# A change to a kernel

A Trainium2 kernel in Tile for eight cores. Each change is traced through the code before it is run; then its result is given, and at the end why.

## The inputs

From the reference program:

~~~python
D_MODEL = 1024
BATCH = 1
SEQ = 2048
DEPTH = 1
CHUNK = 64
Q_BLOCK = 128
HEAD_DIM = 64
D_MIX = D_MODEL
A_HEADS = 8
A_WIDTH = A_HEADS * HEAD_DIM
A_KV_DIM = HEAD_DIM
IDX_HEADS = 4
IDX_DIM = 64
TOPK_MAX = 256
B_HEADS = 8
B_KV_HEADS = 2
B_GROUP = B_HEADS // B_KV_HEADS
B_WIDTH = B_HEADS * HEAD_DIM
WINDOW = 128
WIN_CHUNKS = WINDOW // CHUNK
N_ALIBI = A_HEADS + B_HEADS
ALPHA = (2 * DEPTH) ** 0.25
BETA = (8 * DEPTH) ** -0.25
LN_EPS = 1e-5
SPLITS = (A_WIDTH, A_KV_DIM, A_KV_DIM, A_WIDTH, IDX_HEADS * IDX_DIM, IDX_DIM, IDX_HEADS,
          B_WIDTH, B_KV_HEADS * HEAD_DIM, B_KV_HEADS * HEAD_DIM, B_WIDTH)
IN_COLS = sum(SPLITS)
V_SLICES = (2, 9)
kernel_name = "hybrid_dsa_swa_sink_deepnorm"
_drawn_inputs = setup_float32
def setup_float32(seed: int = 0) -> dict:
    key = jax.random.key(0)
    k_x, k_in, k_out, k_sink, k_g, k_b = jax.random.split(key, 6)
    x = jax.random.normal(k_x, (BATCH, SEQ, D_MODEL), jnp.float32)
    col_scale = np.concatenate([np.full((s,), BETA if i in V_SLICES else 1.0, np.float32)
                                for i, s in enumerate(SPLITS)])
    w_in = (jax.random.normal(k_in, (DEPTH, D_MODEL, IN_COLS), jnp.float32)
            * (D_MODEL ** -0.5) * jnp.asarray(col_scale))
    w_out = jax.random.normal(k_out, (DEPTH, D_MIX, D_MODEL), jnp.float32) * (D_MIX ** -0.5) * BETA
    sinks = jax.random.normal(k_sink, (DEPTH, B_HEADS), jnp.float32) * 0.5
    ln_g = 1.0 + 0.02 * jax.random.normal(k_g, (DEPTH, D_MODEL), jnp.float32)
    ln_b = 0.02 * jax.random.normal(k_b, (DEPTH, D_MODEL), jnp.float32)
    return {"x": x, "w_in": w_in, "w_out": w_out, "sinks": sinks, "ln_g": ln_g, "ln_b": ln_b}
def setup_float32(seed=0):
    import zlib
    import numpy as np
    out = dict(_drawn_inputs(seed))
    spreads = {}
    factors = {}
    for name, (base, spread) in spreads.items():
        noise = np.random.default_rng([zlib.crc32(name.encode()), seed]).standard_normal(out[name].shape)
        drawn = base * np.exp(spread * noise) if base else spread * noise
        out[name] = __import__('jax').numpy.asarray(drawn.astype(out[name].dtype))
    for name, factor in factors.items():
        out[name] = (out[name] * factor).astype(out[name].dtype)
    return out
def setup_inputs():
    return {k: jnp.asarray(v).astype(jnp.bfloat16) for k, v in setup_float32(0).items()}
~~~

## The kernel

This version passes the check below. Parts that the changes do not touch are left out, as marked.

~~~python
import math
from statistics import NormalDist
import numpy as np
import ml_dtypes
import concourse.bass as bass
import concourse.tile as tile
from concourse import mybir
from concourse.kernels.custom_comms.mesh import tile_mesh_einops_device
from concourse.libnrt import PhysicalAddress, get_dma_mask_from_physical
from concourse.replica_groups import logical_to_physical_core_id
BF = mybir.dt.bfloat16
F32 = mybir.dt.float32
ACTF = mybir.ActivationFunctionType
ALU = mybir.AluOpType
AX = mybir.AxisListType
bf = ml_dtypes.bfloat16
GROUP = [list(range(8))]
NP = 8
PEN = 2.0 ** 60
CLIP = 0.75
DELTA = 4.0
EPSZ = 2.0 ** -100
SLOPES = np.array([2.0 ** (-8.0 * (i + 1) / 16) for i in range(16)], dtype=np.float32)
SLA, SLB = SLOPES[0::2], SLOPES[1::2]
ALPHA = float(2 ** 0.25)
NEG = -1e18
HO = [0, 2, 4, 6, 1, 3, 5, 7]
def input_shard_spec():
    return {}
def split3(v):
    h = v.astype(bf)
    m = (v - h.astype(np.float32)).astype(bf)
    l = (v - h.astype(np.float32) - m.astype(np.float32)).astype(bf)
    return h, m, l
def host_consts():
    ident = np.eye(128, dtype=np.float32)
# ... lines 37 to 91 left out
    tie = np.zeros((18, 2048), np.float32)
    tie[0] = -((s + 1) // 128 * 128)
    tie[1] = -((s + 1) % 128)
# ... lines 95 to 109 left out
    sm = np.tile(np.array([1, -1, 0, 1, 2, 3, 4, 5, 6, 7, 8], np.float32)[None], (128, 1))
    return dict(ident=ident.astype(bf), perm=perm.astype(bf), alq=alq.reshape(8, 8, 2048).astype(bf), alk=alk.astype(bf),
                e2=e2.reshape(8, 128, 128).astype(bf), eb=eb.reshape(8, 128, 64).astype(bf),
                vis=vis, tab=tab.reshape(128, 16), tie=tie.astype(bf), tsel=tsel.astype(bf), hide=hide.reshape(128, 512).astype(bf), sm=sm,
                tq=tq, ebl=ebl, pos=s.astype(np.float32)[None])
def kernel(tc, ins, outs):
    nc = tc.nc
    C = {k: nc.inline_tensor(v, name="cst_" + k) for k, v in host_consts().items()}
# ... lines 118 to 121 left out
    SYNC = mybir.DependencyInfo(mybir.DependencyClass.Sync, mybir.DependencyReason.DATA)
# ... lines 123 to 130 left out
    ):
        def psa():
            return PSA.tile([128, 512], F32, name="ps")
        def psl():
            return PSL.tile([128, 2, 512], F32, name="pl")
        def psbf():
            t = PSA.tile([128, 512], F32, name="ps")
            return t[:].bitcast(BF).rearrange("p (k c) -> p k c", k=8)
        wv = w_in.rearrange("(k p) c -> p k c", p=128)
        early = P.tile([128, 7168], BF, name="early")
        xk = early[:, 0:2048].rearrange("p (a d) -> p a d", a=2)
        def loadw(name, c0, n, o=None):
            if o is None:
                tl = P.tile([128, 8, n], BF, name=name)[:]
            else:
                tl = early[:, o:o + 8 * n].rearrange("p (k c) -> p k c", k=8)
            return tl, nc.sync.dma_start(out=tl, in_=wv[:, :, c0:c0 + n])
        ident = P.tile([128, 128], BF, name="ident")
        perm = P.tile([128, 128], BF, name="perm")
# ... lines 150 to 155 left out
        xq = P.tile([128, 2, 1024], BF, name="xq")
# ... lines 157 to 160 left out
        e2 = P.tile([128, 8, 16], BF, name="e2")
        eb = P.tile([128, 64], BF, name="eb")
        qa = P.tile([128, 8, 256], BF, name="qa")
        R1 = P.tile([128, 8, 2, 256], BF, name="R1")
        nc.sync.dma_start(out=R1[64:72, :, 1, :], in_=C["alk"].rearrange("a (r c) -> a r c", r=8))
        nc.sync.dma_start(out=qa[64:72, :, :], in_=C["alq"][bass.ds(pid, 1), :, :].rearrange("o a (h q) -> (o a) h q", h=8))
        big = {0: P.tile([128, 4096], BF, name="big0"), 1: P.tile([128, 4096], BF, name="big1"),
               2: P.tile([128, 8192], BF, name="big2")}
        WOFF = {0: (0, 0), 1476: (1, 0), 640: (2, 0), 2244: (2, 4096)}
        bulk = []
        def loadbig(c0):
            u, o = WOFF[c0]
            v = big[u][:, o:o + 4096].rearrange("p (k c) -> p k c", k=8)
            bulk.append(nc.sync.dma_start(out=v, in_=wv[:, :, c0:c0 + 512]))
            return v
# ... lines 176 to 179 left out
        w_qb = loadbig(1476)
        bulk.append(nc.sync.dma_start(out=e2[:], in_=C["e2"][bass.ds(pid, 1), :, :].rearrange("o p (h c) -> (o p) h c", h=8)))
        bulk.append(nc.sync.dma_start(out=eb[:], in_=C["eb"][bass.ds(pid, 1), :, :].rearrange("o p c -> (o p) c")))
        hide = P.tile([128, 4, 128], BF, name="hide")
        bulk.append(nc.sync.dma_start(out=hide[:], in_=C["hide"].rearrange("p (a q) -> p a q", a=4)))
        tq = P.tile([128, 2], F32, name="tq")
        bulk.append(nc.sync.dma_start(out=tq[:], in_=C["tq"][bass.ds(pid, 1), :, :].rearrange("o p c -> (o p) c")))
        ebl = P.tile([64, 128], F32, name="ebl")
        bulk.append(nc.sync.dma_start(out=ebl[:], in_=C["ebl"][bass.ds(pid, 1), :, :].rearrange("o p c -> (o p) c")))
        wo = P.tile([128, 8, 1024], BF, name="wo")
        bulk.append(nc.sync.dma_start(out=wo[:, 0:4, :], in_=w_out[0:512, :].rearrange("(k p) c -> p k c", p=128)))
        bulk.append(nc.sync.dma_start(out=wo[:, 4:8, :], in_=w_out[512:1024, :].rearrange("(k p) c -> p k c", p=128)))
        lg = P.tile([128, 1024], BF, name="lg")
        lb = P.tile([128, 1024], BF, name="lb")
        bulk.append(nc.sync.dma_start(out=lg[:], in_=ins["ln_g"][0:1, :].broadcast_to([128, 1024])))
        bulk.append(nc.sync.dma_start(out=lb[:], in_=ins["ln_b"][0:1, :].broadcast_to([128, 1024])))
        vis = P.tile([128, 16], F32, name="vis")
        nc.gpsimd.dma_start(out=vis[:], in_=C["vis"][:, :])
        tab = P.tile([128, 8, 2], F32, name="tab")
        nc.gpsimd.dma_start(out=tab[:], in_=C["tab"].rearrange("p (c t) -> p c t", t=2))
        sm = P.tile([128, 11], F32, name="sm")
        nc.gpsimd.dma_start(out=sm[:], in_=C["sm"][:, :])
        tsel = P.tile([128, 128], BF, name="tsel")
        nc.vector.memset(tsel[:], 0.0)
        nc.gpsimd.dma_start(out=tsel[0:18, :], in_=C["tsel"][:, :])
        tie = P.tile([128, 2048], BF, name="tie")
        nc.vector.memset(tie[:], 0.0)
        nc.gpsimd.dma_start(out=tie[0:18, :], in_=C["tie"][:, :])
        sk = P.tile([128, 4], BF, name="sk")
        for u in range(2):
            nc.gpsimd.dma_start(out=sk[64 * u:64 * u + 64, :], in_=ins["sinks"][0:1, u::2].broadcast_to([64, 4]))
        Z = P.tile([128, 2, 5], F32, name="Z")
        skc = P.tile([128, 4], F32, name="skc")
        skn = P.tile([128, 4], F32, name="skn")
        onef = P.tile([128, 1], F32, name="onef")
# ... lines 215 to 222 left out
        warm = P.tile([128, 1], F32, name="warm")
        nc.gpsimd.memset(warm[:], 0.0)
        nc.scalar.activation(warm[:], warm[:], ACTF.Silu)
        fuel = P.tile([128, 512], BF, name="fuel")
        nc.vector.memset(fuel[:], 0.0)
        def keep_warm(n, ps):
            for _ in range(n):
                nc.tensor.matmul(ps, lhsT=fuel[:, 0:128], rhs=fuel[:], start=True, stop=True)
        keep_warm(10, psa()[:])
        xkT = early[:, 2048:4096].rearrange("p (k c) -> p k c", k=8)
        xqT = P.tile([128, 8, 256], BF, name="xqT")
        def xpose(src, dst, idn):
            for t in range(2):
                pt = psbf()
                for k in range(8):
                    nc.tensor.transpose(pt[:, k, :], src[:, t, 128 * k:128 * k + 128], idn[:])
                if t == 0:
                    nc.vector.tensor_copy(dst[:, :, 0:128], pt)
                else:
                    nc.vector.tensor_copy(dst[:, 0:4, 128:256], pt[:, 0:4, :])
                    nc.scalar.copy(dst[:, 4:8, 128:256], pt[:, 4:8, :])
        def projT(ps, lhs, rhs):
            for k in range(8):
                nc.tensor.matmul(ps, lhsT=lhs(k), rhs=rhs[:, k, :], start=(k == 0), stop=(k == 7))
        xpose(xk, xkT, ident)
        S1 = P.tile([64, 2, 256], BF, name="S1")
# ... lines 249 to 253 left out
        S2 = P.tile([128, 648], BF, name="S2")
        R2 = P.tile([128, 8, 648], BF, name="R2")
        with tc.collective(replica_groups=GROUP, shared_outs=[R1[0:64]], sems=1) as cg:
# ... lines 257 to 262 left out
            qi = P.tile([128, 4, 256], BF, name="qi")
            nc.gpsimd.memset(qi[64:128], 0.0)
            wi = P.tile([128, 2, 4], F32, name="wi")
            dg = P.tile([128, 2, 4, 128], BF, name="dg")
            for t in (1, 0):
# ... lines 268 to 272 left out
                for h in range(4):
                    eng = nc.vector if t == 1 else nc.gpsimd
                    dgi = eng.tensor_scalar(dg[:, t, h, :], ident[:], wi[:, t, h:h + 1], None, ALU.mult)
                    if t == 1 and h == 0:
                        tc.add_manual_dep(first_bulk.ins, dgi.ins.name, SYNC, reason="behind the first exchange")
            xqTa = P.tile([128, 16, 16, 8], BF, name="xqTa")
# ... lines 279 to 301 left out
        def exchange2():
            with tc.collective(replica_groups=GROUP, shared_outs=[R2[:]], sems=1) as cg:
                n2 = cg.remote_dma_broadcast_einops(R2[:], S2[:], remote_sem=cg.sems[0], repeat="R p f -> S p R f")
                cg.wait_inc(cg.sems[0], n2, acquire=[R2[:]])
        def va_blk(b):
            o = 256 + 196 * (b % 2)
            return R2[:, b // 2, o:o + 65]
        def vb_blk(c0, kv):
            o = 256 + 196 * (c0 % 2) + 65 + 64 * kv
            return R2[:, c0 // 2, o:o + 64]
        NK = [1024, 2048]
        Sc = [P.tile([128, NK[t]], F32, name="Sc%d" % t) for t in range(2)]
        bs = P.tile([128, 2, 2, 6], F32, name="bs")
        def score_dots(t, sc):
            R = W.tile([128, 4, 512], BF, name="R")
# ... lines 317 to 328 left out
        def score_sum(t, sc, R):
# ... lines 330 to 339 left out
            if sc <= t:
                nc.vector.bn_stats(bs[:, t, sc, :], ps[:])
        def proj_qa(po):
            for m in range(4):
                projT(po[:, m // 2, 256 * (m % 2):256 * (m % 2) + 256], lambda k: w_qa[:, k, 128 * m:128 * m + 128], xqT)
        def evict_qa(po, u, v, eng):
            eng(qa[0:64, 4 * u + 2 * v:4 * u + 2 * v + 2, :], po[64 * u:64 * u + 64, v].rearrange("p (b q) -> p b q", b=2), 0.125)
        qb = P.tile([128, 32, 2, 4, 8], BF, name="qb")
        nc.gpsimd.memset(qb[0:64, :, 1], 0.0)
        nc.gpsimd.memset(qb[64:128, :, 0], 0.0)
        def wide():
            return PSO.tile([128, 2, 512], F32, name="O")
        def proj_qb():
            po = wide()
            proj_heads(po, w_qb)
            return po
        def proj_heads(po, w):
            for m in range(4):
                projT(po[:, m // 2, 256 * (m % 2):256 * (m % 2) + 256], lambda k: w[:, k, 128 * m:128 * m + 128], xqA)
        def evict_qb(po, kv, u, eng):
            eng(qb[64 * kv:64 * kv + 64, :, kv, u::2, :].rearrange("p c m i -> p m c i"),
                po[64 * u:64 * u + 64, kv, :].rearrange("p (m c i) -> p m c i", m=2, i=8), 0.125)
        gA = P.tile([128, 2, 512], BF, name="gA")
        gB = P.tile([128, 4, 256], BF, name="gB")
        silus = []
        def proj_ga():
            po = wide()
            for t in range(2):
                for k in range(8):
                    nc.tensor.matmul(po[:, t, :], lhsT=xqT[:, k, 128 * t:128 * t + 128], rhs=w_ga[:, k, :],
                                     start=(k == 0), stop=(k == 7))
            return po
        def silu(dst, po):
            silus.append(nc.scalar.activation(dst[:].rearrange("p a b -> p (a b)"), po[:].rearrange("p a b -> p (a b)"), ACTF.Silu))
        def cs(n):
            return n
        Pb = P.tile([128, 32, 64], BF, name="Pb")
        ones = P.tile([128, 64], BF, name="ones")
        nc.gpsimd.memset(ones[:], 1.0)
        vbS = P.tile([128, 16, 128], BF, name="vbS")
        def shift_vb():
            for a in range(2):
                o = 256 + 196 * a + 65
                nc.sync.dma_start(out=vbS[64:128].rearrange("p (r a) d -> p a r d", a=2)[:, a],
                                    in_=R2[0:64, :, o:o + 128])
            nc.gpsimd.memset(vbS[0:64, 0, :], 0.0)
            nc.sync.dma_start(out=vbS[0:64].rearrange("p (r a) d -> p a r d", a=2)[:, 1],
                                in_=R2[64:128, :, 256 + 65:256 + 65 + 128])
            nc.sync.dma_start(out=vbS[0:64].rearrange("p (r a) d -> p a r d", a=2)[:, 0, 1:8],
                                in_=R2[64:128, 0:7, 452 + 65:452 + 65 + 128])
        yB = P.tile([128, 32, 4, 8], BF, name="yB")
        es = P.tile([128, 4, 8], F32, name="es")
        def window_logits(g):
            ps = psa()
            for u in range(8):
                n = 8 * g + u
                c = cs(n)
                if c == 0:
                    nc.tensor.matmul(ps[:, 64 * u:64 * u + 64], lhsT=R2[:, 0, 0:128], rhs=qb[:, n],
                                     start=True, stop=True)
                    continue
                s0 = 64 * (c - 1)
                r0, o0 = s0 // 256, s0 % 256
                if o0 + 128 <= 256:
                    nc.tensor.matmul(ps[:, 64 * u:64 * u + 64], lhsT=R2[:, r0, o0:o0 + 128], rhs=qb[:, n],
                                     start=True, stop=True)
                else:
                    nc.tensor.matmul(ps[0:64, 64 * u:64 * u + 64], lhsT=R2[:, r0, 192:256], rhs=qb[:, n],
                                     start=True, stop=True)
                    nc.tensor.matmul(ps[64:128, 64 * u:64 * u + 64], lhsT=R2[:, r0 + 1, 0:64], rhs=qb[:, n],
                                     start=True, stop=True)
            return ps
        def window_exp(g, ps):
            pe_ = W.tile([128, 8, 64], BF, name="pe_")
            nc.scalar.activation(pe_[:].rearrange("p a b -> p (a b)"), ps[:], ACTF.Exp)
            return pe_
        def window_mult(g, pe_):
            nc.vector.tensor_tensor(Pb[:, 8 * g:8 * g + 8, :], pe_[:], eb[:].unsqueeze(1).broadcast_to([128, 8, 64]),
                                    ALU.mult)
            if g == 0:
                nc.vector.memset(Pb[0:64, 0, :], 0.0)
                nc.vector.tensor_tensor(Pb[64:128, 0, :], pe0[64:128, :], eb[64:128, :], ALU.mult)
        def window_first():
            ps0 = wide()[:, 0, :]
            nc.tensor.matmul(ps0[64:128, 0:64], lhsT=R2[:, 0, 0:64], rhs=qb[:, 0], start=True, stop=True)
            return ps0
        pe0 = P.tile([128, 64], BF, name="pe0")
        def window_first_exp(ps0):
            nc.scalar.activation(pe0[64:128, :], ps0[64:128, 0:64], ACTF.Exp)
        def window_sums(g, po, pl):
            for u in range(16):
                n = 16 * g + u
                c = cs(n)
                for kv in range(2):
                    if c % 2 == 1:
                        vv = vb_blk((c - 1) // 2, kv)
                    else:
                        vv = vbS[:, c // 2, 64 * kv:64 * kv + 64]
                    for w in range(2):
                        nc.tensor.matmul(po[64 * w:64 * w + 64, 32 * u + 16 * kv:32 * u + 16 * kv + 16], lhsT=vv,
                                         rhs=Pb[:, n, 32 * kv:32 * kv + 32].rearrange("p (m w i) -> p w m i", w=2, i=8)[:, w],
                                         start=True, stop=True, skip_group_check=True)
            for w in range(2):
                nc.tensor.matmul(pl[64 * w:64 * w + 64, :], lhsT=ones[:],
                                 rhs=Pb[:, 16 * g:16 * g + 16, :].rearrange("p n (m w i) -> p w n m i", w=2, i=8)[:, w],
                                 start=True, stop=True, skip_group_check=True)
            ls = W1.tile([128, 16, 4, 8], F32, name="ls")
            rc = W1.tile([128, 512], F32, name="rc")
            return po, pl, ls, rc
        wsum = [P.tile([128, 1], F32, name="wsum%d" % t) for t in range(2)]
        def window_ls(w, t):
            nc.vector.scalar_tensor_tensor(w[2][:].rearrange("p c j i -> p c (j i)"), w[1].rearrange("p (c s) -> p c s", c=16), 0.0,
                                           es[:].rearrange("p j i -> p (j i)").unsqueeze(1).broadcast_to([128, 16, 32]), ALU.add, ALU.add,
                                           accum_out=wsum[t][:])
            nc.gpsimd.tensor_scalar(Z[:, t, 3:4], wsum[t][:], 1e19, None, ALU.is_gt)
        def window_recip(w):
            rc = w[3]
            after_table(nc.scalar.activation(rc[:], w[2][:].rearrange("p c j i -> p (c j i)"), ACTF.Ln))
            nc.scalar.activation(rc[:], rc[:], ACTF.Exp, scale=-1.0)
        def window_out(g, w):
            tmp = W1.tile([128, 512], F32, name="tmp")
            nc.vector.scalar_tensor_tensor(tmp[:], w[0], 1.0 / ALPHA, w[3][:], ALU.mult, ALU.mult)
            nc.gpsimd.tensor_tensor(yB[:, 16 * g:16 * g + 16],
                                    tmp[:].rearrange("p (c j i) -> p c j i", j=4, i=8),
                                    gB[:, :, 128 * g:128 * g + 128].rearrange("p j (c i) -> p c j i", i=8), ALU.mult)
        PB = [P.tile([128, 7168], BF, name="early"), P.tile([128, 4096], BF, name="big0"),
              P.tile([128, 4096], BF, name="big1"), P.tile([128, 8192], BF, name="big2")]
        NQ = [[128 - 16 * max(0, b - 8 * t) for b in range(8 * t + 8)] for t in range(2)]
# ... lines 468 to 475 left out
        def Pv(t, b):
            u, o = off[t, b]
            return PB[u][:, o:o + 8 * NQ[t][b]].rearrange("p (h q) -> p h q", h=8)
        def attn_logits(t, b, masked):
            nq = NQ[t][b]
            ps2 = psl()
            for g in range(2):
                lv = ps2[:, g, 0:4 * nq].rearrange("p (h q) -> p h q", h=4)
                nc.tensor.matmul(lv, lhsT=R1[0:72, b // 2, 1, 128 * (b % 2):128 * (b % 2) + 128],
                                 rhs=qa[0:72, 4 * g:4 * g + 4, 128 * t:128 * t + nq], start=True, stop=not masked)
                if masked:
                    nc.tensor.matmul(lv, lhsT=sel[t][:, 128 * b:128 * b + 128], rhs=hide[:, :, 0:nq], start=False, stop=True)
            return ps2
        def attn_exp(t, b, ps2):
            nq = NQ[t][b]
            nc.scalar.activation(Pv(t, b).rearrange("p (g h) q -> p g (h q)", g=2), ps2[:, :, 0:4 * nq], ACTF.Exp)
            if b >= 8 * t:
                nc.gpsimd.tensor_tensor(Pv(t, b)[:, :, nq - 16:nq], Pv(t, b)[:, :, nq - 16:nq], e2[:], ALU.mult)
        I32 = mybir.dt.int32
        junkd = P.tile([128, 1024], BF, name="junkd")
        junka = P.tile([128, 2048], BF, name="junka")
        zc = P.tile([128, 4], F32, name="zc")
# ... lines 498 to 500 left out
        V = nc.vector
        TT = V.tensor_tensor
        def st(name, shape, dt=F32):
            return P.tile([128] + shape, dt, name=name)[:]
        X = [st("X%d" % u, [2, 2]) for u in range(2)]
        PZ = st("PZ", [2, 2])
        LH, SB, HL = st("LH", [2, 2]), st("SB", [2, 2]), st("HL", [2, 2])
        E = st("E", [2, 2])
# ... lines 509 to 517 left out
        def count(x_):
            nc.scalar.activation(junka[:], Sc[1][:], ACTF.Sign, bias=x_[:, 0, 1:2], scale=-1.0, accum_out=cS)
            V.tensor_scalar(junkd[:], Sc[0][:], x_[:, 0, 0:1], None, ALU.is_ge, ALU.add, accum_out=cA)
        def b2(m):
            return m.unsqueeze(1).broadcast_to([128, 2, 2])
# ... lines 523 to 544 left out
        def count_act(dst, src, u, t):
            nc.scalar.activation(junka[:, 0:1024], src, ACTF.Sign, bias=(zc[:, 0:1], tab[:, 7, t:t + 1])[u], scale=-1.0, accum_out=dst)
        def zeros_b():
            count_act(cz[0], Sc[1][:, 0:1024], 0, 1)
            count_act(cz[1], Sc[1][:, 0:1024], 1, 1)
        def zeros_a():
            count_act(cz[4], Sc[0][:], 0, 0)
            count_act(cz[5], Sc[0][:], 1, 0)
        def zeros_last():
            count_act(cz[2], Sc[1][:, 1024:2048], 0, 1)
            V.tensor_scalar(junkd[:], Sc[1][:, 1024:2048], tab[:, 7, 1:2], None, ALU.is_ge, ALU.add, accum_out=cz[3])
        def zeros_early():
            for u, pt in enumerate((X[1], PZ)):
                V.scalar_tensor_tensor(pt[:, 1, 0:1], cz[4 + u], -0.5, tab[:, 6, 0:1], ALU.mult, ALU.add)
                V.scalar_tensor_tensor(pt[:, 1, 1:2], cz[u], -0.5, tab[:, 6, 1:2], ALU.mult, ALU.add)
        def search_init(lin, x0):
            V.scalar_tensor_tensor(PZ[:, 1, 1:2], cz[3], -512.0, PZ[:, 1, 1:2], ALU.add, ALU.add)
            V.scalar_tensor_tensor(X[1][:, 1, 1:2], cz[2], -0.5, X[1][:, 1, 1:2], ALU.mult, ALU.add)
            V.tensor_scalar(nm, PZ[:, 1, :], 0.0, None, ALU.is_le)
            V.tensor_scalar(pm, X[1][:, 1, :], 0.0, None, ALU.is_gt)
            V.copy_predicated(X[0][:, 0, :], nm, x0[:, 1, :])
            V.copy_predicated(X[0][:, 0, :], pm, x0[:, 0, :])
        def search_bracket(lin):
            V.copy_predicated(LH[:, 0, :], pm, X[1][:, 0, :])
            V.copy_predicated(LH[:, 1, :], pm, lin[:, 1, :])
            V.copy_predicated(LH[:, 0, :], nm, lin[:, 2, :])
            V.copy_predicated(LH[:, 1, :], nm, PZ[:, 0, :])
            V.copy_predicated(X[1], b2(nm), PZ)
            V.tensor_scalar(SB, LH, CLIP, None, ALU.mult)
        def remember(x_):
            TT(e_, x_[:, 1, :], x_[:, 1, :], ALU.mult)
            V.tensor_scalar(m3, e_, 16.0, None, ALU.is_le)
            V.copy_predicated(E, b2(m3), x_)
        def search_pass(it, bg):
            G = nc.gpsimd if it > 0 else V
            x_, xp = X[it % 2], X[(it + 1) % 2]
            f, fp = x_[:, 1, :], xp[:, 1, :]
            last = it == NP - 1
            count(x_)
            if it == 0:
                search_bracket(sst[0])
            else:
                if not last:
                    G.tensor_scalar(x75, xp[:, 0, :], CLIP, None, ALU.mult)
                    G.tensor_scalar(m2[:, 0, :], fp, 0.0, None, ALU.is_gt)
                    G.tensor_scalar(m2[:, 1, :], fp, 0.0, None, ALU.is_le)
                G.tensor_tensor(e_, fp, fp, ALU.mult)
                G.tensor_scalar(m3, e_, 16.0, None, ALU.is_le)
            if not last:
                G.tensor_tensor(t_, fp, tab[:, 4, :], ALU.subtract)
                G.tensor_tensor(w_, x_[:, 0, :], xp[:, 0, :], ALU.subtract)
                G.tensor_scalar(sg_, w_, 0.0, 2 * DELTA, ALU.is_gt, ALU.mult)
                G.tensor_tensor(kd, t_, sg_, ALU.add)
                G.tensor_scalar(x25, x_[:, 0, :], 1.0 - CLIP, None, ALU.mult)
                if it > 0:
                    V.copy_predicated(SB, m2, b2(x75))
                G.tensor_tensor(HL, SB, b2(x25), ALU.add)
            bg()
            if it > 0:
                V.copy_predicated(E, b2(m3), xp)
            def diff(t, raw, sc):
                c = slice(t, t + 1)
                if not last:
                    V.scalar_tensor_tensor(d_[t], raw, -sc, kd[:, c], ALU.mult, ALU.add)
                V.scalar_tensor_tensor(f[:, c], raw, sc, tab[:, 3, c], ALU.mult, ALU.add)
            def ratio(t):
                V.reciprocal(d_[t], d_[t])
                TT(p_[t], f[:, t:t + 1], w_[:, t:t + 1], ALU.mult)
            def step(t):
                V.scalar_tensor_tensor(p_[t], p_[t], d_[t], x_[:, 0, t:t + 1], ALU.mult, ALU.add)
            def clip(t):
                V.tensor_scalar(xp[:, 0, t:t + 1], p_[t], HL[:, 0, t:t + 1], HL[:, 1, t:t + 1], ALU.max, ALU.min)
            diff(0, cA, 1.0)
            if last:
                diff(1, cS, -0.5)
                remember(x_)
            else:
                ratio(0)
                diff(1, cS, -0.5)
                step(0)
                ratio(1)
                step(1)
                clip(1)
                clip(0)
        sel = [P.tile([128, NK[t]], BF, name="sel%d" % t) for t in range(2)]
        NM = 7
        mT = P.tile([128, NM, 128], BF, name="mT")
        Wt = [P.tile([128, NK[t]], F32, name="Wt%d" % t) for t in range(2)]
        cat = P.tile([128, 2, 9], F32, name="cat")
        nE = st("nE", [2])
        c16 = P.tile([128, 16], F32, name="c16")
        def pen(h):
            sl = slice(1024 * h, 1024 * h + 1024)
            nc.scalar.activation(Wt[1][:, sl], Sc[1][:, sl], ACTF.Relu, bias=nE[:, 1:2], scale=PEN)
        jj, sb = st("jj", [2]), st("sb", [2])
        def search_check():
            nc.gpsimd.tensor_scalar(jj, E[:, 1, :], -1.0, 4.25, ALU.mult, ALU.add)
            nc.gpsimd.tensor_scalar(jj, jj, 12582912.0, -12582912.0, ALU.add, ALU.add)
            nc.gpsimd.tensor_tensor(sb, E[:, 1, :], E[:, 1, :], ALU.mult)
            nc.gpsimd.tensor_scalar(sb, sb, 16.0, None, ALU.is_gt)
            nc.gpsimd.tensor_tensor(sb, sb, tab[:, 5, :], ALU.mult)
            nc.gpsimd.tensor_scalar(Z[:, :, 2], sb, 0.0, 1.0, ALU.max, ALU.min)
        def extract_T(t):
            V.tensor_copy(cat[:, t, 0:1], E[:, 0, t:t + 1])
            T, o9 = st("T%d" % t, [1]), st("o9%d" % t, [9])
            V.scalar_tensor_tensor(o9, sm[:, 2:11], jj[:, t:t + 1], cat[:, t, :], ALU.is_equal, ALU.mult, accum_out=T)
            TT(T, T, tab[:, 5, t:t + 1], ALU.min)
            for u in range(t + 1):
                sl = slice(1024 * u, 1024 * u + 1024)
                V.tensor_scalar(sel[t][:, sl], Sc[t][:, sl], T, None, ALU.is_lt)
        def mask_T():
            pt = psl()[:, 0, :].bitcast(BF).rearrange("p (k c) -> p k c", k=8)
            for b in range(NM):
                nc.tensor.transpose(pt[:, b, :], sel[1][:, 128 * b:128 * b + 128], ident[:])
            V.tensor_scalar(mT[:], pt[:, 0:NM, :], -1.0, 1.0, ALU.mult, ALU.add)
        def attn_mult(b):
            TT(Pv(1, b), Pv(1, b), mT[:, b, :].unsqueeze(1).broadcast_to([128, 8, 128]), ALU.mult)
        def attn_pv(t, O, b, start, stop):
            nq = NQ[t][b]
            for p_, h in enumerate(HO):
                nc.tensor.matmul(O[h // 4][0:nq, 65 * (h % 4):65 * (h % 4) + 65], lhsT=Pv(t, b)[:, p_, :],
                                 rhs=va_blk(b), start=(start and h % 4 == 0), stop=stop,
                                 skip_group_check=True)
        every = [[[nc.dram_tensor("every%d%d%d" % (e, t, u), [16, 7, 8, 512], BF) for u in range(2)] for t in range(2)] for e in range(2)]
        lc = [P.tile([128, 8], F32, name="lc%d" % t) for t in range(2)]
        junk4 = P.tile([128, 4], F32, name="junk4")
        def normalise(t, O):
            ygs = []
            rl = W.tile([128, 8], F32, name="rl")
            Ovs = [O[g][:, 0:260].rearrange("p (h e) -> p h e", e=65) for g in range(2)]
            for g in range(2):
                V.tensor_scalar(lc[t][:, 4 * g:4 * g + 4], Ovs[g][:, :, 64], 1e-30, 1e30, ALU.max, ALU.min)
            V.reciprocal(rl[:], lc[t][:])
            for g in range(2):
                ya = W1.tile([128, 4, 64], F32, name="ya%d" % g)
                yg = W.tile([128, 256], BF, name="yg%d" % g)
                TT(ya[:], Ovs[g][:, :, 0:64], rl[:, 4 * g:4 * g + 4].unsqueeze(2).broadcast_to([128, 4, 64]), ALU.mult)
                V.scalar_tensor_tensor(yg[:], ya[:].rearrange("p h e -> p (h e)"), 1.0 / ALPHA,
                                       gA[:, t, 256 * g:256 * g + 256], ALU.mult, ALU.mult)
                ygs.append(yg)
            for g in range(2):
                V.scalar_tensor_tensor(junk4[:], Ovs[g][:, :, 64], 0.0, lc[t][:, 4 * g:4 * g + 4], ALU.add, ALU.not_equal,
                                       accum_out=Z[:, t, g:g + 1])
            return ygs
        bad = P.tile([16, 4], F32, name="bad")
        bads = P.tile([16, 8, 4], F32, name="bads")
        flag = P.tile([16, 1], I32, name="flag")
        ones16 = P.tile([128, 16], F32, name="ones16")
        nc.gpsimd.memset(ones16[:], 1.0)
        nc.gpsimd.memset(bad[:], 0.0)
        def share_flag(O, cc):
            ps = O[0][0:16, 300:310]
            nc.tensor.matmul(ps, lhsT=ones16[:], rhs=Z[:].rearrange("p t c -> p (t c)"), start=True, stop=True, skip_group_check=True)
            V.reduce_max(bad[:, 0:1], ps, axis=AX.X)
            return cc.remote_dma_broadcast_einops(bads[:], bad[:], remote_sem=cc.sems[4], repeat="R p f -> S p R f")
        def any_flag(n, cc):
            cc.wait_inc(cc.sems[4], n, acquire=[bads[:]])
            V.reduce_max(flag[:], bads[:].rearrange("p r c -> p (r c)"), axis=AX.X)
            return nc.values_load(flag[0:1, 0:1], engines=[ENG.PE, ENG.DVE, ENG.Activation, ENG.Pool])
        def recompute(t, po, Op, S_):
# ... lines 705 to 711 left out
            skb, skf = W1.tile([64, 1], BF, name="skb"), W1.tile([64, 1], F32, name="skf")
# ... lines 713 to 717 left out
            mw, lw, ew = (W1.tile([64, 4], F32, name=n) for n in ("mw", "lw", "ew"))
            tr_ = S_[:, 1, :].bitcast(BF).rearrange("p (k c) -> p k c", c=64)
            def b4(v):
                return v[:].unsqueeze(2).broadcast_to([64, 4, 128])
# ... lines 722 to 752 left out
            D = Wt[0][:] if t == 0 else Sc[1][:]
            L = Wt[1][:, 0:nk]
# ... lines 755 to 758 left out
            PT = PB[0][:, 2048:2048 + nk].rearrange("p (b q) -> p b q", q=128)
            ygs = [W.tile([128, 256], BF, name="yg%d" % g) for g in range(2)]
            mx, l1 = W1.tile([128, 1], F32, name="mx"), W1.tile([128, 1], F32, name="l1")
# ... lines 762 to 784 left out
            out_second(po, out_transpose(ygs, S_))
        def out_first(t, po):
            for n2 in range(2):
                sl = slice(512 * n2, 512 * n2 + 512)
                nc.tensor.matmul(po[n2], lhsT=ident[:], rhs=xq[:, t, sl], start=True, stop=False)
                for k in range(4):
                    nc.tensor.matmul(po[n2], lhsT=yBT[t][:, k, :], rhs=wo[:, 4 + k, sl], start=False, stop=False)
        def out_transpose(ygs, pl):
            pts, yTs = [], []
            for g in range(2):
                pt = pl[:, g, :].bitcast(BF).rearrange("p (k c) -> p k c", k=8)
                for k in range(2):
                    nc.tensor.transpose(pt[:, k, :], ygs[g][:, 128 * k:128 * k + 128], perm[:])
                pts.append(pt)
            for g in range(2):
                yT = W1.tile([128, 2, 128], BF, name="yT%d" % g)
                nc.scalar.copy(yT[:], pts[g][:, 0:2, :])
                yTs.append(yT)
            return yTs
        def out_second(po, yTs):
            for g in range(2):
                for n2 in range(2):
                    for k in range(2):
                        nc.tensor.matmul(po[n2], lhsT=yTs[g][:, k, :], rhs=wo[:, 2 * g + k, 512 * n2:512 * n2 + 512],
                                         start=False, stop=(g == 1 and k == 1))
        def layer_norm(t, po):
            sd = W.tile([128, 2, 6], F32, name="sd")
            for n2 in range(2):
                V.bn_stats(sd[:, n2, :], po[n2])
            mv = W.tile([128, 2], F32, name="mv")
            V.bn_aggr(mv[:], sd[:])
            rs = W.tile([128, 1], F32, name="rs")
            after_table(nc.scalar.activation(rs[:], mv[:, 1:2], ACTF.Ln, bias=zc[:, 3:4]))
            nc.scalar.activation(rs[:], rs[:], ACTF.Exp, scale=-0.5)
            nm = W.tile([128, 1], F32, name="nm")
            V.scalar_tensor_tensor(nm[:], mv[:, 0:1], -1.0, rs[:], ALU.mult, ALU.mult)
            yn = [W1.tile([128, 512], BF, name="yn%d" % u) for u in range(2)]
            yo = [W.tile([128, 512], BF, name="yo%d" % u) for u in range(2)]
            for n2 in range(2):
                sl = slice(512 * n2, 512 * n2 + 512)
                nc.scalar.activation(yn[n2][:], po[n2], ACTF.Identity, bias=nm[:], scale=rs[:])
                TT(yn[n2][:], yn[n2][:], lg[:, sl], ALU.mult)
                TT(yo[n2][:], yn[n2][:], lb[:, sl], ALU.add)
            return yo
        def ship(t, yo, cc, again=None):
            for arm in tc.SwitchCoreId([mybir.EngineType.Pool] + ([mybir.EngineType.SP] if again is None else []), n=512):
                if again is None:
                    send(t, yo, cc, arm, every[0], 0)
                else:
                    with tc.If(again > 0):
                        for v in range(2):
                            send(v, yo[v], cc, arm, every[1], 5)
        def send(t, yo, cc, arm, ev, s0):
            q = nc.gpsimd if s0 else nc.sync
            rank = arm.logical % 8
# ... lines 840 to 842 left out
            if rank == 0:
                if t == 0 and s0 == 0:
                    cc.wait_entry_barrier(synchronizes=[e[:, :, :, :] for x_ in every for ee in x_ for e in ee])
                for u in range(2):
                    q.dma_start(out=ov[t, :, :, 0, 512 * u:512 * u + 512], in_=yo[u][:])
                for u in range(2):
                    cc.wait_inc(cc.sems[s0 + 2 * t + u], sum(m.bit_count() for m in masks[1:]), acquire=[ev[t][u][:, :, :, :]])
                    q.dma_start(out=oh[t, :, 8:64, 512 * u:512 * u + 512], in_=ev[t][u].rearrange("c r i d -> c (r i) d"))
            else:
# ... lines 852 to 855 left out
        yBT = [P.tile([128, 4, 128], BF, name="yBT%d" % t) for t in range(2)]
        def wfin(t):
            nc.gpsimd.tensor_copy(yBT[t][:].rearrange("p j (c i) -> p j c i", i=8),
                                  yB[:, 16 * t:16 * t + 16].rearrange("p c j i -> p j c i"))
        ENG = mybir.EngineType
        NOSYNC = mybir.DependencyInfo(mybir.DependencyClass.NoSync, mybir.DependencyReason.DATA)
        table = []
        def load_table():
            p = nc.scalar.preload_act_table_set("natural_log_exp_and_others")
            for i in silus:
                tc.add_manual_dep(p.ins, i.ins.name, NOSYNC, reason="tables")
            table.append(p)
        def after_table(i):
            tc.add_manual_dep(i.ins, table[0].ins.name, NOSYNC, reason="tables")
        with tc.manual_schedule(engines={ENG.PE, ENG.DVE, ENG.Activation}):
            order = [(1, 0), (1, 1), (0, 0), (0, 1), (1, 2), (1, 3)]
            Rs, L, S, WL = {}, {}, {}, {}
            for n, (t, sc) in enumerate(order):
                Rs[n], f = score_dots(t, sc)
                if n == 0:
                    for d in bulk:
                        tc.add_manual_dep(d.ins, f.ins.name, SYNC, reason="bulk loads behind the first exchange")
# ... lines 878 to 888 left out
            exchange2()
            shift_vb()
            zeros_early()
            gb_ = psl()
            proj_heads(gb_, w_gb)
            S["q"] = psl()
            proj_heads(S["q"], w_qb)
            ga_ = proj_ga()
            search_init(*sst)
            def before(it):
                if it == 1:
                    S["qa"] = psl()
                    proj_qa(S["qa"])
                elif it == 3:
                    WL[0] = window_logits(0)
                    WL[1] = window_logits(1)
                    WL["f"] = window_first()
                elif it == 6:
                    L[0] = attn_logits(1, 0, False)
                    L[1] = attn_logits(1, 1, False)
            mul, mulv = nc.scalar.mul, V.tensor_scalar_mul
            PW = {}
            def acts(it):
                if it == 0:
                    silu(gB, gb_)
                elif it == 1:
                    evict_qb(S["q"], 1, 0, mul)
                    evict_qb(S["q"], 1, 1, mul)
                elif it == 2:
                    silu(gA, ga_)
                    load_table()
                elif it == 3:
                    PW[0] = window_exp(0, WL[0])
                    WL[2] = window_logits(2)
                    window_first_exp(WL["f"])
                    PW[1] = window_exp(1, WL[1])
                    WL[3] = window_logits(3)
                elif it == 4:
                    PW[2] = window_exp(2, WL[2])
                    PW[3] = window_exp(3, WL[3])
                    after_table(nc.scalar.activation(es[:], skc[:].unsqueeze(2).broadcast_to([128, 4, 8]), ACTF.Exp))
                    ww = wide()
                    S["w"] = window_sums(0, ww[:, 0, :], ww[:, 1, :])
                elif it == 5:
                    evict_qa(S["qa"], 0, 0, mul)
                    evict_qa(S["qa"], 0, 1, mul)
                    S["w1"] = window_sums(1, psa()[:], psa()[:])
                elif it == 6:
                    window_recip(S["w"])
                    attn_exp(1, 0, L[0])
                    L[2] = attn_logits(1, 2, False)
                elif it == 7:
                    attn_exp(1, 1, L[1])
                    L[3] = attn_logits(1, 3, False)
                    ww = wide()
                    S["po"] = [ww[:, 0, :], ww[:, 1, :]]
                    out_first(0, S["po"])
            def dves(it):
                if it == 1:
                    evict_qb(S["q"], 0, 0, mulv)
                elif it == 2:
                    evict_qb(S["q"], 0, 1, mulv)
                elif it == 3:
                    evict_qa(S["qa"], 1, 0, mulv)
                elif it == 4:
                    window_mult(0, PW[0])
                    window_mult(1, PW[1])
                elif it == 5:
                    window_mult(2, PW[2])
                    window_mult(3, PW[3])
                    evict_qa(S["qa"], 1, 1, mulv)
                elif it == 6:
                    window_ls(S["w"], 0)
                elif it == 7:
                    window_out(0, S["w"])
                    wfin(0)
                    window_ls(S["w1"], 1)
            for it in range(NP):
                before(it)
                search_pass(it, lambda: dves(it))
# ... lines 969 to 973 left out
            search_check()
            TT(Wt[0][:], Sc[0][:], Wt[0][:], ALU.add)
            for h in (1, 0):
                sl = slice(1024 * h, 1024 * h + 1024)
                nc.gpsimd.tensor_tensor(Wt[1][:, sl], Sc[1][:, sl], Wt[1][:, sl], ALU.subtract)
            window_recip(S["w1"])
            V.max(cat[:, 0, 1:9], Wt[0][:])
            keep_warm(4, S["w1"][1])
            for b in range(2, NM):
                attn_exp(1, b, L[b])
                if b + 2 < NM:
                    L[b + 2] = attn_logits(1, b + 2, False)
            extract_T(0)
            V.max(c16[:, 8:16], Wt[1][:, 1024:2048])
            window_out(1, S["w1"])
            wfin(1)
            V.max(c16[:, 0:8], Wt[1][:, 0:1024])
            V.max(cat[:, 1, 1:9], c16[:])
            extract_T(1)
            O = [psa()[:], psa()[:]]
            def masked(t, b):
                attn_exp(t, b, attn_logits(t, b, True))
            masked(0, 0)
            masked(0, 1)
            for b in range(2, 8):
                masked(0, b)
                attn_pv(0, O, b - 2, b == 2, False)
            mask_T()
            attn_pv(0, O, 6, False, False)
            attn_pv(0, O, 7, False, True)
            yg = normalise(0, O)
            with tc.collective(replica_groups=GROUP, shared_outs=[e[:, :, :, :] for x_ in every for ee in x_ for e in ee] + [bads[:]], sems=9) as cc:
                masked(1, 7)
                masked(1, 8)
                for b in range(NM):
                    attn_mult(b)
                yT = out_transpose(yg, psl())
                masked(1, 9)
                masked(1, 10)
                out_second(S["po"], yT)
                O = [psa()[:], psa()[:]]
                seq = [0, 7, 1, 8, 2, 9, 3, 10, 4, 11, 5, 12, 6, 13, 14, 15]
                done = 0
                for b in range(11, 16):
                    masked(1, b)
                    for c in seq[done:done + 2]:
                        attn_pv(1, O, c, c == 0, False)
                    done += 2
                yo = layer_norm(0, S["po"])
                ship(0, yo, cc)
                po = [psl()[:, 0, :], psl()[:, 0, :]]
                out_first(1, po)
                for c in seq[done:]:
                    attn_pv(1, O, c, False, c == 15)
                tr = wide()
                yg = normalise(1, O)
                keep_warm(2, tr[:, 0, :])
                yT = out_transpose(yg, wide())
                nf = share_flag(O, cc)
                out_second(po, yT)
                yo = layer_norm(1, po)
                ship(1, yo, cc)
                again = any_flag(nf, cc)
                yo2 = [[PB[1][:, 1024 * t + 512 * u:1024 * t + 512 * u + 512] for u in range(2)] for t in range(2)]
                with tc.If(again > 0):
                    Op, S_ = psa(), wide()
                    for t in range(2):
                        po = [psl()[:, 0, :], psl()[:, 0, :]]
                        recompute(t, po, Op[:], S_)
                        for u, y in enumerate(layer_norm(t, po)):
                            V.tensor_copy(yo2[t][u][:], y[:])
                ship(2, yo2, cc, again)
~~~

## The check

Each version is built for the chip and then run in the instruction-level simulator with its race detector on. The run must end, and the outputs must be finite and agree with the reference within bounds. A version can fail by a data race, a semaphore race, a deadlock, NaN or inf, wrong values, a read of memory that it has not written, or a refusal by the build. The simulator fills memory that was never written with NaN and refuses most reads of bytes that still belong to an earlier tile. Tile gives a tile its slot at its first write; tiles of one tag take their slots in the order in which the code first writes them, while other ready work may be reordered; a deadlock over slots is found when the kernel is built.

## Change 1, to the kernel above

~~~diff
--- before.py
+++ after.py
@@ -420,7 +420,7 @@
                 nc.vector.memset(Pb[0:64, 0, :], 0.0)
                 nc.vector.tensor_tensor(Pb[64:128, 0, :], pe0[64:128, :], eb[64:128, :], ALU.mult)
         def window_first():
-            ps0 = wide()[:, 0, :]
+            ps0 = psl()[:, 0, :]
             nc.tensor.matmul(ps0[64:128, 0:64], lhsT=R2[:, 0, 0:64], rhs=qb[:, 0], start=True, stop=True)
             return ps0
         pe0 = P.tile([128, 64], BF, name="pe0")
@@ -627,7 +627,7 @@
                 clip(1)
                 clip(0)
         sel = [P.tile([128, NK[t]], BF, name="sel%d" % t) for t in range(2)]
-        NM = 7
+        NM = 5
         mT = P.tile([128, NM, 128], BF, name="mT")
         Wt = [P.tile([128, NK[t]], F32, name="Wt%d" % t) for t in range(2)]
         cat = P.tile([128, 2, 9], F32, name="cat")
@@ -889,79 +889,65 @@
             exchange2()
             shift_vb()
             zeros_early()
+            S["q"] = psl()
+            proj_heads(S["q"], w_qb)
             gb_ = psl()
             proj_heads(gb_, w_gb)
-            S["q"] = psl()
-            proj_heads(S["q"], w_qb)
             ga_ = proj_ga()
             search_init(*sst)
             def before(it):
-                if it == 1:
-                    S["qa"] = psl()
-                    proj_qa(S["qa"])
-                elif it == 3:
+                if it == 2:
                     WL[0] = window_logits(0)
                     WL[1] = window_logits(1)
                     WL["f"] = window_first()
-                elif it == 6:
-                    L[0] = attn_logits(1, 0, False)
-                    L[1] = attn_logits(1, 1, False)
+                elif it == 3:
+                    S["qa"] = psl()
+                    proj_qa(S["qa"])
             mul, mulv = nc.scalar.mul, V.tensor_scalar_mul
             PW = {}
             def acts(it):
                 if it == 0:
-                    silu(gB, gb_)
-                elif it == 1:
                     evict_qb(S["q"], 1, 0, mul)
                     evict_qb(S["q"], 1, 1, mul)
+                elif it == 1:
+                    evict_qb(S["q"], 0, 0, mul)
+                    evict_qb(S["q"], 0, 1, mul)
                 elif it == 2:
+                    silu(gB, gb_)
+                elif it == 3:
                     silu(gA, ga_)
                     load_table()
-                elif it == 3:
+                elif it == 4:
                     PW[0] = window_exp(0, WL[0])
                     WL[2] = window_logits(2)
                     window_first_exp(WL["f"])
                     PW[1] = window_exp(1, WL[1])
                     WL[3] = window_logits(3)
-                elif it == 4:
+                elif it == 5:
                     PW[2] = window_exp(2, WL[2])
                     PW[3] = window_exp(3, WL[3])
                     after_table(nc.scalar.activation(es[:], skc[:].unsqueeze(2).broadcast_to([128, 4, 8]), ACTF.Exp))
                     ww = wide()
                     S["w"] = window_sums(0, ww[:, 0, :], ww[:, 1, :])
-                elif it == 5:
+                elif it == 6:
                     evict_qa(S["qa"], 0, 0, mul)
                     evict_qa(S["qa"], 0, 1, mul)
                     S["w1"] = window_sums(1, psa()[:], psa()[:])
-                elif it == 6:
+                elif it == 7:
+                    evict_qa(S["qa"], 1, 1, mul)
+                    L[0] = attn_logits(1, 0, False)
+                    L[1] = attn_logits(1, 1, False)
                     window_recip(S["w"])
-                    attn_exp(1, 0, L[0])
-                    L[2] = attn_logits(1, 2, False)
-                elif it == 7:
-                    attn_exp(1, 1, L[1])
-                    L[3] = attn_logits(1, 3, False)
-                    ww = wide()
-                    S["po"] = [ww[:, 0, :], ww[:, 1, :]]
-                    out_first(0, S["po"])
             def dves(it):
-                if it == 1:
-                    evict_qb(S["q"], 0, 0, mulv)
-                elif it == 2:
-                    evict_qb(S["q"], 0, 1, mulv)
-                elif it == 3:
-                    evict_qa(S["qa"], 1, 0, mulv)
-                elif it == 4:
+                if it == 5:
                     window_mult(0, PW[0])
                     window_mult(1, PW[1])
-                elif it == 5:
+                elif it == 6:
+                    evict_qa(S["qa"], 1, 0, mulv)
                     window_mult(2, PW[2])
                     window_mult(3, PW[3])
-                    evict_qa(S["qa"], 1, 1, mulv)
-                elif it == 6:
+                elif it == 7:
                     window_ls(S["w"], 0)
-                elif it == 7:
-                    window_out(0, S["w"])
-                    wfin(0)
                     window_ls(S["w1"], 1)
             for it in range(NP):
                 before(it)
@@ -976,14 +962,22 @@
             for h in (1, 0):
                 sl = slice(1024 * h, 1024 * h + 1024)
                 nc.gpsimd.tensor_tensor(Wt[1][:, sl], Sc[1][:, sl], Wt[1][:, sl], ALU.subtract)
+            attn_exp(1, 0, L[0])
+            L[2] = attn_logits(1, 2, False)
             window_recip(S["w1"])
             V.max(cat[:, 0, 1:9], Wt[0][:])
             keep_warm(4, S["w1"][1])
-            for b in range(2, NM):
+            for b in range(1, NM):
                 attn_exp(1, b, L[b])
+                if b == 1:
+                    ww = wide()
+                    S["po"] = [ww[:, 0, :], ww[:, 1, :]]
+                    out_first(0, S["po"])
                 if b + 2 < NM:
                     L[b + 2] = attn_logits(1, b + 2, False)
             extract_T(0)
+            window_out(0, S["w"])
+            wfin(0)
             V.max(c16[:, 8:16], Wt[1][:, 1024:2048])
             window_out(1, S["w1"])
             wfin(1)
~~~

### Trace

1. The diff, hunk by hunk.
 - `window_first`: `ps0` moves from `wide()` (PSO, tag "O") to `psl()` (PSL, tag "pl").
 - `NM = 7` becomes `NM = 5`. It sizes `mT` and bounds the loops in `mask_T`, the unmasked exp loop and the `attn_mult` loop.
 - `S["q"]` and `gb_` swap places. `before`, `acts` and `dves` are re-timed. `out_first(0)`, `window_out(0)` and `wfin(0)` leave pass 7.
 - After the search, `attn_exp(1, 0)` and `L[2]` are placed before `window_recip(S["w1"])`. The exp loop starts at 1 and calls `out_first(0, S["po"])` at b == 1. `window_out(0)` and `wfin(0)` follow `extract_T(0)`.

2. Order of "pl" first writes from `exchange2()` on: `S["q"]`, `gb_`, `ps0`, `S["qa"]`, `L[0]`, `L[1]`, `L[2]`, and so on. The pool depths are in left-out lines. Eight banks, with two per `psl` and per `wide`, fit two PSL tiles, one PSO tile and two PSA tiles; that is taken as the tight case.
 - `ps0` in `before(2)` needs `S["q"]` free. Its readers are the four `evict_qb` in `acts(0)` and `acts(1)`, which come earlier.
 - `S["qa"]` in `before(3)` needs `gb_` free. `silu(gB, gb_)` is in `acts(2)`.
 - `L[0]` in `acts(7)` needs `ps0` free. `window_first_exp` is in `acts(4)`.
 - `L[1]` needs `S["qa"]` free. Its last reader, `evict_qa(S["qa"], 1, 1, mul)`, stands just ahead in `acts(7)`.
 The call site of `acts` is in left-out lines; that it follows `search_pass` fits the use of `PW[0]` from `acts(4)` in `dves(5)`. The PSL order closes.

3. Are `qb` and `qa` complete before they are read? `evict_qb` covers (1,0), (1,1), (0,0), (0,1) by `acts(1)`, and `window_logits(0)` is in `before(2)`. `evict_qa` covers (0,0), (0,1) in `acts(6)`, (1,0) in `dves(6)` and (1,1) in `acts(7)`, then `L[0] = attn_logits(1, 0, False)`. Both are complete. ScalarE reads PSUM and writes bf16 SBUF here, which the PSUM page of the Trainium skill allows.

4. Window chain: `PW[0]`, `PW[1]` in `acts(4)`; multiplied in `dves(5)`; `window_sums(0)` in `acts(5)` reads `Pb[:, 0:16]`, written by `window_mult(0)` and `(1)`. `PW[2]`, `PW[3]` in `acts(5)`; multiplied in `dves(6)`; `window_sums(1)` in `acts(6)` reads `Pb[:, 16:32]`. `pe0` is written in `acts(4)`, before `window_mult(0)`. `load_table` is in `acts(3)`, after both silus and before the first exp. Closed.

5. Do the W1 tiles `ls` and `rc` lock up if W1 has one slot? `dves(7)` runs `window_ls(S["w"], 0)` and then `window_ls(S["w1"], 1)`. The second needs the first `ls` released by `window_recip(S["w"])`, on ScalarE in `acts(7)`. What stands ahead of that there is `evict_qa(1, 1)` and the count, neither of which needs the second `window_ls`. VectorE stalls and then goes on. The second `rc`, written by `window_recip(S["w1"])`, needs `window_out(0)`, which on VectorE follows `V.max(cat...)` and `extract_T(0)`; those use `E`, `jj`, `Sc[0]` and `Wt[0]`, none from later ScalarE work. No cycle is seen with per-engine order.

6. `S["po"] = wide()` is first written by `out_first(0)` at b == 1. If PSO has one slot, the earlier tile `S["w"]` must be released by `window_out(0, S["w"])`, later in the code. TensorE would wait for VectorE; VectorE's path there needs no TensorE work behind `out_first`. So the slot alone is a stall, not a cycle.

7. What does `out_first(0)` read? It quotes `lhsT=yBT[t][:, k, :]` for k = 0..3 with t = 0. The only printed writer of `yBT[0]` is `wfin(0)`: `nc.gpsimd.tensor_copy(yBT[t][:]...`, which reads `yB[:, 0:16]` from `window_out(0)`. Before the change `dves(7)` ran `window_out(0)` and `wfin(0)`, and `acts(7)` then ran `out_first(0)`. Now the order in the code is:
 - b = 1: `attn_exp(1, 1, L[1])`, `out_first(0, S["po"])`, `L[3]`;
 - b = 2: `attn_exp`, `L[4]`; b = 3, 4: `attn_exp`;
 - `extract_T(0)`, `window_out(0, S["w"])`, `wfin(0)`.
 Can the dependency tracker still place the write first? It records a read before a later write as write-after-read: `wfin(0)` must wait for `out_first(0)`. TensorE also keeps the code's order under `manual_schedule`. Nothing makes the matmul wait for the copy; the dependency runs the other way. `yBT` is allocated just above `wfin`, with no memset. The matmul therefore reads a tile that nothing has written, on every schedule.

8. Could the missing slot make this a cycle at build instead? A tile gets its slot at its first write, which is `wfin(0)`, and that write waits for the reader. If the scheduler treats the absent slot as something to wait for, the build would report a deadlock. The printed code does not settle this; the underlying fault is the read of an unwritten tile.

9. `NM = 5`, by hand. Unmasked blocks of t = 1: `attn_exp(1, 0)`, then `range(1, 5)`, so 0 to 4. `L[b + 2]` exists for 2, 3, 4, so all five indices are present. `mask_T` and `attn_mult` cover 0 to 4. The masked blocks are unchanged: `masked(1, 7)`, 8, 9, 10, then `range(11, 16)`. Who writes `Pv(1, 5)` and `Pv(1, 6)`? No printed line does. Yet `seq = [0, 7, 1, 8, 2, 9, 3, 10, 4, 11, 5, 12, 6, ...]` makes `attn_pv(1, O, 5, ...)` and `attn_pv(1, O, 6, ...)` read them. The offsets are in left-out lines; those regions hold either unwritten bytes of the new `PB` tile, bytes of an earlier tile, or another block's probabilities. At best the sums for those 256 keys are wrong.

10. Forecast. The pool rotations, the evictions and the window chain close. Two faults remain. The first met is `out_first(0)` reading `yBT[0]` ahead of its only printed writer `wfin(0)`, certain from the order of the code. The second is blocks 5 and 6 of the second query tile, read but not computed. Both are reads of memory never written for that use. A build-time deadlock over the slot of `yBT[0]` is the main alternative.

Verdict before the run: it reads memory that it has not written, or goes out of bounds (chance of passing: 2 in 100).

### Result

The version read memory that it had not written, or went out of bounds.

~~~text
concourse.bass_interp.WorkerFailure: Worker process crashed during simulation: 1 (exit code 1), 2 (exit code 1), 3 (exit code 1), 4 (exit code 1), 5 (exit code 1), 6 (exit code 1), 7 (exit code 1), 8 (exit code 1)
Worker 1 raised RuntimeError: Attempt to read data for sbuf tensor yBT0_428 (id: 112) accessed memory that's uninitialized
(The other workers' errors are in this exception's `raised`, and on stderr.)
~~~

## Trying a fix

Step 7 found it: the message's `yBT0_428` is `yBT[0]`, read by `out_first(0, S["po"])` before `wfin(0)`. The read must follow that copy, keeping `extract_T(0)` first. Step 9's blocks 5 and 6, likewise read unwritten, need masked exps under `NM = 5`.

~~~diff
--- before.py
+++ after.py
@@ -970,8 +970,4 @@
             for b in range(1, NM):
                 attn_exp(1, b, L[b])
-                if b == 1:
-                    ww = wide()
-                    S["po"] = [ww[:, 0, :], ww[:, 1, :]]
-                    out_first(0, S["po"])
                 if b + 2 < NM:
                     L[b + 2] = attn_logits(1, b + 2, False)
@@ -979,4 +975,7 @@
             window_out(0, S["w"])
             wfin(0)
+            ww = wide()
+            S["po"] = [ww[:, 0, :], ww[:, 1, :]]
+            out_first(0, S["po"])
             V.max(c16[:, 8:16], Wt[1][:, 1024:2048])
             window_out(1, S["w1"])
@@ -998,5 +997,6 @@
             yg = normalise(0, O)
             with tc.collective(replica_groups=GROUP, shared_outs=[e[:, :, :, :] for x_ in every for ee in x_ for e in ee] + [bads[:]], sems=9) as cc:
-                masked(1, 7)
+                for b in range(NM, 8):
+                    masked(1, b)
                 masked(1, 8)
                 for b in range(NM):
~~~

`out_first(0)` now follows both the writer of `yBT[0]` and the last read of `S["w"]`, so data and slot are ready without a cycle. `masked(1, 5)` and `masked(1, 6)` run after `extract_T(1)` and before `seq` reaches those blocks; each `psl` tile is freed by its own exp. The block offsets are left out: likely disjoint, since 17408 columns fit in 23552. A second fault in the re-timed passes is the remaining risk, and a small one. Chance of passing: 88 in 100.

The patched version passed the check.

The run confirms that the order of `yBT[0]` is mended and that the slots close; the patched version was not run on a chip. The patch cures the fault and keeps `NM = 5`. It gives up the place of `out_first(0, S["po"])` inside the exp loop, ahead of `extract_T(0)`. The hunk for blocks 5 and 6 was never tested alone. That the block offsets are disjoint was a guess at left-out lines. The try also calls blocks 5 and 6 "read unwritten"; the printed lines show only that nothing computed them for that use, and their bytes may have held something else.

## Why change 1 failed

The rule comes from the message and the code: a dependency follows the order in which the code is traced, so a read traced before the write gets no wait on it. In the first kernel `dves(7)` held `wfin(0)` and `acts(7)` held `out_first(0, S["po"])`, which kept that order, as long as `acts(7)` is called after `search_pass`; that call is in left-out lines. A chip would be harmed as well: the matmuls would add old SBUF bytes in place of the window branch's output (not run).

The trace in hindsight. Step 7 decided it. The result settles step 8: the build gave a program, so the unwritten tile led to a refused read and no slot deadlock. Step 2 guessed the pool depths, and it, with steps 4 and 5, leaned on the unprinted call of `acts`. Step 9's second fault, blocks 5 and 6 of t = 1 summed but not computed, was not reached in the failing run. The patched version computes both with `masked(1, b)` and passes; no run shows what that fault alone would have done.

To carry over. When a write or a read is moved in a Tile kernel, check that every read that needs the written data still stands after that write in the code; a read traced before a write gets no wait for it.
